# A change to a kernel

A Trainium2 kernel in raw Bass. Each change is traced through the code before it is run; then its result is given, and at the end why.

## The inputs

From the reference program:

~~~python
D_MODEL = 2048
BATCH = 1
SEQ = 256
DEPTH = 1
MIX_WIDTH = D_MODEL
DIFF_WIDTH = MIX_WIDTH // 2
MLA_WIDTH = MIX_WIDTH - DIFF_WIDTH
DIFF_HEAD_DIM = 64
DIFF_V_DIM = 2 * DIFF_HEAD_DIM
DIFF_HEADS = DIFF_WIDTH // DIFF_V_DIM
DIFF_ROT_DIM = DIFF_HEAD_DIM // 4
ROPE_THETA = 500000.0
LAMBDA_INIT_STD = 0.1
MLA_V_DIM = 128
MLA_HEADS = MLA_WIDTH // MLA_V_DIM
MLA_NOPE_DIM = 128
MLA_ROPE_DIM = 64
MLA_ROPE_THETA = 10000.0
Q_LORA_RANK = D_MODEL // 4
KV_LORA_RANK = D_MODEL // 8
D_FF = 4 * D_MODEL
Q_BLOCK = 128
NORM_EPS = 1e-6
N_MOD = 6
DIFF_Q_COLS = DIFF_HEADS * 2 * DIFF_HEAD_DIM
DIFF_K_COLS = DIFF_HEADS * 2 * DIFF_HEAD_DIM
DIFF_V_COLS = DIFF_HEADS * DIFF_V_DIM
IN_COLS = DIFF_Q_COLS + DIFF_K_COLS + DIFF_V_COLS + Q_LORA_RANK + KV_LORA_RANK + MLA_ROPE_DIM
HEAD_DIM = 64
A_Q_HEADS = 12
A_KV_HEADS = 4
A_GROUP = A_Q_HEADS // A_KV_HEADS
WINDOW = 128
BLOCK = 128
B_HEADS = 12
C_HEADS = 4
C_HEAD_DIM = 128
MEM_TOKENS = 256
N_BRANCHES = 3
EPS = 1e-6
def setup_inputs(seed=0):
    out = dict(first_inputs(seed))
    for name, value in second_inputs(seed + 1).items():
        if name != "x":
            out[name + "_2"] = value
    return out
def setup_inputs(seed=0):
    import zlib
    import numpy as np
    out = dict(_drawn_inputs(seed))
    spreads = {}
    factors = {'g_norm_mix': 8.0,
     'lambda_q1': 46.634,
     'lambda_k1': 64.0,
     'lambda_q2': 8.0,
     'lambda_k2': 8.0,
     'g_diff_sub': 7.286,
     'g_q_a': 8.0,
     'g_kv_a': 8.0,
     'g_norm_ffn': 3.498,
     'g_final': 2.795,
     'norm_gain_2': 7.348,
     'mem_norm_gain_2': 8.0,
     'q_gain_a_2': 8.0,
     'k_gain_a_2': 8.0,
     'sinks_a_2': 64.0,
     'q_gain_b_2': 8.0,
     'k_gain_b_2': 8.0,
     'q_gain_c_2': 8.0,
     'k_gain_c_2': 8.0}
    for name, (base, spread) in spreads.items():
        noise = np.random.default_rng([zlib.crc32(name.encode()), seed]).standard_normal(out[name].shape)
        drawn = base * np.exp(spread * noise) if base else spread * noise
        out[name] = __import__('jax').numpy.asarray(drawn.astype(out[name].dtype))
    for name, factor in factors.items():
        out[name] = (out[name] * factor).astype(out[name].dtype)
    return out
~~~

## The kernel

This version passes the check below. Parts that the changes do not touch are left out, as marked.

~~~python
from collections import deque
from contextlib import ExitStack
import numpy as np
import concourse.bass as bass
from concourse import mybir
F32 = mybir.dt.float32
F32R = mybir.dt.float32r
I32 = mybir.dt.int32
ALU = mybir.AluOpType
ACT = mybir.ActivationFunctionType
AX = mybir.AxisListType.X
P = 128
D = 2048
EPS = 1e-6
LAM0 = 0.8 - 0.6 * float(np.exp(-0.0))
NRAW, NSPLIT = 4, 3
MAGIC = 12582912.0
RSEED = float(0x5F3759DF)
TWO_PI = (6.28125, 1.93500518798828125e-3, 3.0199160510240e-7)
PI_CLAMP = 3.1415925
C_ID, C_ONE, C_U, C_REL, C_MASK, C_INV, C_END = 0, 128, 256, 512, 896, 1280, 1320
V_SHM, V_SCM, V_SHF, V_SCF, V_GM, V_GF, V_N2, V_MN = [16 * i for i in range(8)]
V_C, V_QA, V_KVA, V_SUB, V_QGA, V_KGA, V_QGB, V_KGB, V_QGC, V_KGC, V_GG, V_END = (
    128, 144, 148, 150, 151, 152, 153, 154, 155, 156, 157, 173)
class Queue:
    def __init__(self, sem):
        self.sem, self.n, self.items = sem, 0, []
    def put(self, fn, *waits, mark=True):
        flat = []
        for w in waits:
            flat += w if isinstance(w, list) else [w]
        self.items.append((flat, fn, self.sem if mark else None, 1))
        self.n += mark
        return (self.sem, self.n)
    def dma(self, out, in_, counter, *waits):
        flat = []
        for w in waits:
            flat += w if isinstance(w, list) else [w]
        counter[1] += 16
        self.items.append((flat, lambda e: e.dma_start(out, in_), counter[0], 16))
        return (counter[0], counter[1])
    def tok(self):
        return (self.sem, self.n)
    def run(self, eng):
        seen = {}
        for waits, fn, sem, by in self.items:
            for s, v in waits:
                if v > seen.get(id(s), 0):
                    eng.wait_ge(s, v)
                    seen[id(s)] = v
            ins = fn(eng)
            if sem is not None:
                ins.then_inc(sem, by)
class Bank:
    def __init__(self, ap):
        self.ap, self.free, self.busy = ap, [], False
    def release(self, tokens):
        self.free, self.busy = tokens, False
class Lhs:
    def __init__(self, hi, lo, n):
        self.hi, self.lo, self.ready, self.free = hi, lo, [None] * (n // 2), []
# ... lines 62 to 64 left out
def build(nc, ctx, a, out):
    def sb(name, shape, dt=F32, scope=ctx):
        return scope.enter_context(nc.sbuf_tensor(name, shape, dt))
    def sem(name):
        return ctx.enter_context(nc.semaphore(name))
    PE, AC, DV, PO = (Queue(sem(f"s_{n}")) for n in ("pe", "act", "dve", "pool"))
# ... lines 71 to 73 left out
    rows = [Bank(sb(f"row{i}", [P, 2, 512])) for i in range(3)]
# ... lines 75 to 80 left out
    cst = sb("cst", [P, C_END])
    vec = sb("vec", [P, V_END])
# ... lines 83 to 85 left out
    mv = sb("mv", [P, 2, 512])
    hn_sq = Bank(sb("hn_sq", [P, 1024]))
    trig = sb("trig", [P, 2, 80])
    SQ = [hn_sq]
    rot = [sb(f"rot{i}", [P, 128]) for i in range(4)]
    G = [ctx.enter_context(nc.psum_tensor(f"g{i}", [P, 512], F32)) for i in range(4)]
    gfree = [[], []]
    GB = [Bank(g) for g in G]
    S0, S1, T, O = (Bank(ctx.enter_context(nc.psum_tensor(n, [P, 512], F32))) for n in ("pS0", "pS1", "pT", "pO"))
    SB, TB, OB, SOB = [S0, S1], [T], [O], [S0, S1, O]
    ident = cst[:, C_ID:C_ID + 128]
    ones = cst[:, C_ONE:C_ONE + 128]
    tri = cst[:, C_U:C_U + 256]
    used = [0]
    def sm(n):
        used[0] += n
        assert used[0] <= 640
        return small[:, used[0] - n:used[0]]
# ... lines 104 to 107 left out
    def grab(ring):
        while all(b.busy for b in ring):
            yield
        b = nxt(ring)
        while b.busy:
            b = nxt(ring)
        b.busy = True
        return b
    def grab2(ring):
        while sum(not b.busy for b in ring) < 2:
# ... lines 118 to 127 left out
        while all(b.busy for b in ring):
# ... lines 129 to 146 left out
    raw_sem = [[sem(f"s_raw{i}"), 0] for i in range(NRAW)]
# ... lines 148 to 150 left out
    def load_to(i):
        while state["load"] < min(i, len(plan)):
            j = state["load"]
            kind, src, n, _ = plan[j]
            dst = raw[:, j % NRAW, 0:2 * n].rearrange("p (k n) -> p k n", k=2)
            landed[j] = SP.dma(dst, src.rearrange("(k p) n -> p k n", p=P), raw_sem[j % NRAW], raw_free[j % NRAW])
            state["load"] += 1
# ... lines 158 to 161 left out
        src = raw[:, j % NRAW, 0:2 * n]
# ... lines 163 to 177 left out
    def consume_to(i):
        while state["split"] < min(i, len(plan)):
            consume()
# ... lines 181 to 185 left out
    bg = deque()
    started, counts, t_of = set(), {}, {}
    def pump(n=1, width=2):
        for _ in range(n):
            live = 0
            for g in list(bg):
                if live < width or g in started:
                    started.add(g)
                    live += 1
                    if next(g, "end") == "end":
                        bg.remove(g)
# ... lines 197 to 199 left out
    def drain(width=2):
        while bg:
            pump(1, width)
            spare()
    def mark(name, tok):
        counts[name] = counts.get(name, 0) + 1
        t_of[name] = tok
# ... lines 207 to 209 left out
    def run(u, steps=1, width=2):
        par = state["unit"] % 2
        state["unit"] += 1
        lhs, n, K = u["lhs"], u["n"], u["K"]
        for b in GB[2 * par:2 * par + 2]:
            while b.busy:
                pump(1, 4)
            gfree[par] = gfree[par] + b.free
            b.free = []
        for i, j in enumerate(u["tiles"]):
            consume_to(ahead_of(j))
            s, t_lo = halves[j]
            pair = i + u["k_off"] // 2
            while lhs.ready[pair] is None:
                pump(1, 3)
            for kk in range(2):
                k = 2 * i + kk
                ka = k + u["k_off"]
                h = whi[:, s % NSPLIT, kk * n:kk * n + n]
                l = wlo[:, s % NSPLIT, kk * n:kk * n + n]
                for t in range(2):
                    o = G[2 * par + t][:, 0:n]
                    xh = lhs.hi[:, ka, t * P:t * P + P]
                    xl = lhs.lo[:, ka, t * P:t * P + P]
                    first, last = k == 0, k == K - 1
                    w = [t_lo, lhs.ready[pair]] + (gfree[par] if first else [])
                    PE.put(lambda e, o=o, x=xh, w=h, f=first: e.matmul(o, x, w, start=f, stop=False), w, mark=False)
                    PE.put(lambda e, o=o, x=xh, w=l: e.matmul(o, x, w, start=False, stop=False), mark=False)
                    tok = PE.put(lambda e, o=o, x=xl, w=h, f=last: e.matmul(o, x, w, start=False, stop=f),
                                 mark=kk == 1 and t == 1)
            read[s] = [tok]
            pump(steps, width)
        u["tok"], u["par"] = tok, par
        lhs.free = [tok]
        return par, tok
    nwt = [small[:, 0:32], small[:, 32:64], small[:, 64:96]]
    used[0] = 96
    def rsqrt(ss, n, scale, dst, *waits):
        v, y, t = (x[:, 0:n] for x in nwt)
        k = DV.put(lambda e: e.tensor_scalar(v, ss, scale, EPS, ALU.mult, ALU.add), *waits)
        k = DV.put(lambda e: e.tensor_scalar(y.bitcast(I32), v.bitcast(I32), -0.5, RSEED, ALU.mult, ALU.add), k)
        for i in range(3):
            o = dst if i == 2 else y
            k = DV.put(lambda e: e.tensor_tensor(t, v, y, ALU.mult), k)
            k = DV.put(lambda e: e.tensor_tensor(t, t, y, ALU.mult), k)
            k = DV.put(lambda e: e.tensor_scalar(t, t, -0.5, 1.5, ALU.mult, ALU.add), k)
            k = DV.put(lambda e, o=o: e.tensor_tensor(o, y, t, ALU.mult), k)
        return k
    def split_from(bank, n_k, scales, lhs, k0, tok, extra=()):
        for i in range(n_k):
            src = bank.ap[:, 256 * i:256 * i + 256]
# ... lines 261 to 263 left out
        for i in range(n_k):
            src = bank.ap[:, 256 * i:256 * i + 256]
            hi, lo = lhs.hi[:, k0 + i, :], lhs.lo[:, k0 + i, :]
            tl = DV.put(lambda e, o=lo, s=src, c=scales[i], h=hi: e.scalar_tensor_tensor(
                out=o, in0=s, scalar=c, in1=h.bitcast(F32), op0=ALU.mult, op1=ALU.subtract), th, lhs.free, *extra)
        bank.release([tl])
        lhs.ready[k0 // 2] = tl
    def turn_rows(bank, blocks, *waits):
        for i, src in enumerate(blocks):
            o = bank.ap[:, i * P:i * P + P]
            tok = PE.put(lambda e, o=o, s=src: e.transpose(o, s, ident), *waits, bank.free, mark=i == len(blocks) - 1)
        return tok
# ... lines 276 to 286 stand in the diff
    lhs_q, lhs_kv, lhs_f, lhs_yz, lhs_y = (Lhs(None, None, n) for n in (4, 2, 16, 16, 16))
    def mix(us, adas, first=0):
        built = []
        total = sum((k[1] if isinstance(k, tuple) else k) // 2 for *_, k, _ in us)
# ... lines 291 to 305 left out
    w_mkv, w_in, w_out = a["w_mem_kv_2"][0], a["w_in"][0], a["w_out"][0]
    u_mem = mix([(w_mkv, 0, 512, 16, lhs_mem), (w_mkv, 512, 512, 16, lhs_mem)], parts([0, 4, 1, 5]))
# ... lines 308 to 344 left out
    def gate_plan(j, b):
        u_g[j, b], = mix([(w2, 6156 + D * b + 512 * j, 512, 16, A_)], [])
    for b in range(3):
        gate_plan(0, b)
    for j in range(4):
        for b in range(3):
            if j:
                gate_plan(j, b)
# ... lines 353 to 359 stand in the diff
    ada_done = {}
    silu = sm(16)
    ready_c = {}
    def ada_part(src, t_in, c, k0):
        if k0 == 0:
            accs.append(nxt(acc))
# ... lines 366 to 381 stand in the diff
    def ada_token(c):
        while c not in ada_done:
            ada_reduce(*sums_due.popleft()[1])
        return ada_done[c]
    gate_bias = {}
    def ada_reduce(c, b):
# ... lines 388 to 404 stand in the diff
            t = DV.put(lambda e: e.tensor_tensor(dst, T.ap[:, 0:4], bias, ALU.add), tok, ready_c["vec"])
            if sec % 2:
                gcol = vec[:, (V_GM if sec == 1 else V_GF) + 4 * (c % 4):][:, 0:4]
                tf = DV.put(lambda e: e.scalar_tensor_tensor(out=dst, in0=dst, scalar=1.0, in1=gcol, op0=ALU.add,
                                                             op1=ALU.mult), t)
                ada_done[c] = tf
            else:
# ... lines 412 to 418 stand in the diff
        c = [sem(f"s_ld{len(misc)}"), 0]
# ... lines 420 to 444 stand in the diff
    k1 = DV.put(lambda e: e.scalar_tensor_tensor(out=ec, in0=ec, scalar=1.0, in1=cc, op0=ALU.add, op1=ALU.mult), k1)
    ready_c["silu"] = DV.put(lambda e: e.tensor_scalar(silu, ec, 0.5, None, ALU.mult), k1)
    k = DV.put(lambda e: e.tensor_scalar(vec[:, V_SUB:V_SUB + 1], vec[:, V_SUB:V_SUB + 1], 1.0 - LAM0, None,
                                         ALU.mult), k)
    k = DV.put(lambda e: e.tensor_scalar(vec[:, V_QGA:V_QGA + 1], vec[:, V_QGA:V_QGA + 1], 0.125, None, ALU.mult), k)
    k = DV.put(lambda e: e.tensor_scalar(vec[:, V_QGB:V_QGB + 1], vec[:, V_QGB:V_QGB + 1], 0.125, None, ALU.mult), k)
    k = DV.put(lambda e: e.tensor_tensor(vec[:, V_GG:V_GG + 16], vec[:, V_GG:V_GG + 16], vec[:, V_N2:V_N2 + 16],
# ... lines 452 to 530 stand in the diff
        n = 2 * segs
        ss, rr = st.ap[:, 0:n], st.ap[:, 16:16 + n]
        v = r.ap[:, :, off:off + segs * width].rearrange("p t (s w) -> p t s w", w=width)
        sq = sq_.ap[:, 0:n * width].rearrange("p (n w) -> p n w", w=width)
        for t in range(2):
            k = PO.put(lambda e, t=t: e.tensor_tensor(sq[:, segs * t:segs * t + segs], v[:, t], v[:, t], ALU.mult),
# ... lines 537 to 548 left out
    def mem_keys(r, tok):
        yield from heads_norm(r, 4, 128, tok)
        for j in range(2):
            b = yield from grab(SB)
            k = turn_rows(b, [r.ap[:, t, (2 * j + i) * P:(2 * j + i + 1) * P] for i in range(2) for t in range(2)], r.norm)
            yield
            k2 = AC.put(lambda e, b=b, j=j: e.activation(mkT[:, 2 * j:2 * j + 2, :].rearrange("p a b -> p (a b)"),
                                                    b.ap[:, :], ACT.Copy, scale=vec[:, V_KGC:V_KGC + 1]), k, t_vec)
            b.release([k2])
# ... lines 558 to 578 stand in the diff
            kk = 2 * j + i
            gcol, scol = mods[:, 16 * (sec + 1) + kk:][:, 0:1], mods[:, 16 * sec + kk:][:, 0:1]
            tt = DV.put(lambda e, i=i, g=gcol, s=scol: e.tensor_scalar(
                tm.ap[:, 256 * i:256 * i + 256], b.ap[:, 256 * i:256 * i + 256], g, s, ALU.mult, ALU.add),
# ... lines 583 to 586 left out
        th = AC.put(lambda e: e.activation(hi, tm.ap[:, :], ACT.Copy), tt, lhsA.free)
        yield
        tl = DV.put(lambda e: e.tensor_tensor(lo, tm.ap[:, :], hi.bitcast(F32), ALU.subtract), th, lhsA.free)
        tm.release([tl])
# ... lines 591 to 597 stand in the diff
    region2 = sb("region2", [P, 8192], F32, att)
    part = [region[:, 1024 * i:1024 * i + 1024].rearrange("p (t d) -> p t d", t=2) for i in range(6)]
    omla = region[:, 2048:4096].rearrange("p (t d) -> p t d", t=2)
    odiff = [region[:, 4096 + 1024 * j:5120 + 1024 * j].rearrange("p (t d) -> p t d", t=2) for j in range(2)]
    vm = region[:, 6144:8192].rearrange("p (t d) -> p t d", t=2)
    qnT = region[:, 8192:10240].rearrange("p (h q) -> p h q", h=8)
# ... lines 604 to 608 left out
    krT = hn_sq.ap[:, 0:256]
    lhs_q.hi, lhs_q.lo = lhsA.hi[:, 0:4, :], lhsA.lo[:, 0:4, :]
    lhs_kv.hi, lhs_kv.lo = lhsA.hi[:, 4:6, :], lhsA.lo[:, 4:6, :]
    def rope(x1, x2, segs, half, c0, tok):
        for t in range(2):
            cos = trig[:, t, c0:c0 + half].rearrange("p (a w) -> p a w", a=1).to_broadcast([P, segs, half])
# ... lines 615 to 621 stand in the diff
            k = PO.put(lambda e, r=r, v=v: e.tensor_tensor(v, r[2], r[3], ALU.add), ks)
        return k
    def normed(r, ks, n, d0, extra=()):
        ssq, rq = sm(2), sm(2)
        j = yield from grab(tmps)
        for t in range(2):
            k = AC.put(lambda e, t=t: e.activation(j.ap[:, 0:n], r.ap[:, t, 0:n], ACT.Square,
                                                   accum_out=ssq[:, t:t + 1]), ks, j.free, [AC.tok()])
# ... lines 630 to 640 left out
    def g_kvlat(r, ks):
        kr = rope(r.ap[:, :, 256:288].rearrange("p t (s w) -> p t s w", s=1),
                  r.ap[:, :, 288:320].rearrange("p t (s w) -> p t s w", s=1), 1, 32, 16, ks)
        kr = PO.put(lambda e: e.tensor_copy(r.ap[:, :, 320:384], r.ap[:, :, 256:320]), kr)
# ... lines 645 to 647 left out
        tok = turn_rows(b, [r.ap[:, t, 256:384] for t in range(2)], kr)
# ... lines 649 to 652 left out
    def latents_turned():
        for p in range(3):
            b = take(SB)
            lhs, c0, k0 = (lhs_q, V_QA + 2 * p, 2 * p) if p < 2 else (lhs_kv, V_KVA, 0)
# ... lines 657 to 659 left out
    def g_qk(r, ks, dst, h0, scale, name):
# ... lines 661 to 664 left out
        for p in range(2):
# ... lines 666 to 669 left out
            kk = AC.put(lambda e, o=o, b=b: e.activation(o, b.ap[:, :], ACT.Copy, scale=scale), tok, fence)
# ... lines 671 to 677 left out
    def diff_head(h):
# ... lines 679 to 691 left out
        for c, b in enumerate(bs):
            mc = m.ap[:, 2 * c:2 * c + 2]
            km = DV.put(lambda e, mc=mc, b=b: e.reduce_max(mc, b.ap[:, :].rearrange("p (a b) -> p a b", a=2), AX),
                        tok, m.free)
            km = DV.put(lambda e, mc=mc: e.tensor_scalar(mc, mc, -1.0, None, ALU.mult), km)
            for t in range(2):
                i = 2 * c + t
                ke = AC.put(lambda e, i=i, b=b, t=t: e.activation(
                    pb.ap[:, i, :], b.ap[:, 256 * t:256 * t + 256], ACT.Exp, bias=m.ap[:, i:i + 1],
                    accum_out=s.ap[:, i:i + 1]), km, pb.free, s.free)
            b.release([ke])
# ... lines 703 to 709 stand in the diff
            kt = DV.put(lambda e, t=t: e.scalar_tensor_tensor(out=pb.ap[:, t, :], in0=pb.ap[:, t, :],
                                                              scalar=s.ap[:, t:t + 1], in1=pb.ap[:, 2 + t, :],
                                                              op0=ALU.mult, op1=ALU.add), kt)
        s.release([kt])
        T = yield from grab(TB)
        tok = turn_rows(T, [pb.ap[:, t, P * i:P * i + P] for i in range(2) for t in range(2)], kt)
# ... lines 716 to 728 left out
        dst = odiff[j][:, :, P * hh:P * hh + P]
        k = DV.put(lambda e: e.tensor_copy(dst, O.ap[:, 0:256].rearrange("p (t d) -> p t d", t=2)), tok, fence)
        for t in range(2):
            ka = AC.put(lambda e, t=t: e.activation(O.ap[:, 256 + P * t:384 + P * t], O.ap[:, P * t:P * t + P], ACT.Square,
                                                    accum_out=ssd[:, 8 * j + 4 * t + hh:][:, 0:1]), tok, k)
# ... lines 734 to 763 left out
    def softmax_pv(b, tok, scale, vals, v0, dh, v_name, dst, d0, fold=None):
# ... lines 765 to 767 left out
        km = DV.put(lambda e: e.reduce_max(m.ap[:, 0:2], b.ap[:, :].rearrange("p (a b) -> p a b", a=2), AX),
                    tok, m.free)
        km = DV.put(lambda e: e.tensor_scalar(m.ap[:, 0:2], m.ap[:, 0:2], -scale, None, ALU.mult), km)
        for t in range(2):
            ke = AC.put(lambda e, t=t: e.activation(
                pb.ap[:, t, :], b.ap[:, 256 * t:256 * t + 256], ACT.Exp, bias=m.ap[:, t:t + 1], scale=scale,
                accum_out=s.ap[:, t:t + 1]), km, pb.free, s.free)
# ... lines 775 to 777 left out
        kr = DV.put(lambda e: e.reciprocal(s.ap[:, 0:2], s.ap[:, 0:2]), ke)
        if fold:
            kr = DV.put(lambda e: e.tensor_tensor(s.ap[:, 0:2], s.ap[:, 0:2], fold, ALU.mult), kr)
        T = yield from grab(TB)
        tok = turn_rows(T, [pb.ap[:, t, P * i:P * i + P] for i in range(2) for t in range(2)], ke)
# ... lines 783 to 806 left out
        t_of[id(dst), d0] = k
# ... lines 808 to 810 left out
        T = yield from grab(TB)
        w = [t_of[id(omla), P * h] for h in (2 * p, 2 * p + 1)]
        tok = turn_rows(T, [omla[:, t, (2 * p + i) * P:(2 * p + i + 1) * P] for i in range(2) for t in range(2)],
                        w)
# ... lines 815 to 817 left out
        par, tok = run(u, **kw)
        r = take(rows)
        return r, evac2(par, tok, u["n"], r.ap[:, :, 0:u["n"]], r.free)
    def sum_parts(u, i, dst, *waits):
        par, tok = u
        gfree[par] = [DV.put(lambda e, t=t: e.tensor_tensor(dst[:, t, :], G[2 * par + t][:, :],
                                                            part[i][:, t, :], ALU.add),
                             tok, t_of["part", i], *waits) for t in range(2)]
# ... lines 826 to 829 left out
        T = yield from grab(TB)
        tok = turn_rows(T, [r.ap[:, t, 192 * j:192 * j + P] for j in range(2) for t in range(2)], ks)
# ... lines 832 to 838 left out
        tok = turn_rows(T2, [r.ap[:, t, 384:512] for t in range(2)], kc)
# ... lines 840 to 848 left out
        T = yield from grab(TB)
        tok = turn_rows(T, [r.ap[:, t, 256 * j:256 * j + P] for j in range(2) for t in range(2)], ks)
# ... lines 851 to 867 left out
        r, ks = row_unit(u_q[2 * i], width=4)
        bg.appendleft(g_q(r, ks, i))
        r, ks = row_unit(u_q[2 * i + 1], steps=2, width=4)
# ... lines 871 to 874 left out
        par, tok = run(u_h0[i], width=3)
# ... lines 876 to 878 left out
    r, ks = row_unit(u_lat[0], width=3)
    bg.append(g_lat(r, ks))
    r, ks = row_unit(u_lat[1], width=3)
# ... lines 882 to 912 left out
    drain(width=4)
# ... lines 914 to 919 left out
    hn_sq.free = fence
# ... lines 921 to 924 left out
    def add_in(u, j, g, stats, g_tok, **kw):
        par, tok = run(u, **kw)
        toks, fr = [], []
        for t in range(2):
# ... lines 929 to 936 left out
            if stats:
                q = hn_sq.ap[:, 512 * t:512 * t + 512]
                ka = AC.put(lambda e, t=t, xc=xc, q=q: e.activation(q, xc, ACT.Square,
                                                                    accum_out=ssr[:, 4 * t + j:4 * t + j + 1]),
# ... lines 941 to 944 left out
    def norm_rows(dst, *waits):
        k = DV.put(lambda e: e.reduce_sum(dst, ssr.rearrange("p (t j) -> p t j", j=4), AX), *waits)
# ... lines 947 to 949 left out
    drain()
    k = norm_rows(rr1, [t_of["ssr", j] for j in range(4)])
    lhsA.ready = [None] * 8
    def chunk(jc):
        r = yield from grab(rows)
        xc = [xr[:, t, 512 * jc:512 * jc + 512] for t in range(2)]
        kr = [AC.put(lambda e: e.activation(r.ap[:, 0, :], xc[0], ACT.Copy, scale=rr1[:, 0:1]), k_rr, r.free, x_tok[jc]),
              DV.put(lambda e: e.tensor_scalar(r.ap[:, 1, :], xc[1], rr1[:, 1:2], None, ALU.mult), k_rr, r.free,
# ... lines 958 to 964 stand in the diff
        ada_token(c)
    for jc in range(4):
        bg.append(chunk(jc))
    gate_bias[5] = load(PO, gt[:, :], a["b_ada"][0:1, 5 * D:6 * D].to_broadcast([P, D]), [DV.tok()])
    ssg = sm(8)
    def final_chunk(j):
        for p in range(2):
            k0 = 4 * j + 2 * p
# ... lines 973 to 976 left out
        for t in range(2):
# ... lines 978 to 981 left out
            t_of["ssg"] = AC.put(lambda e, t=t, xc=xc, q=q: e.activation(q, xc, ACT.Square,
                                                                         accum_out=ssg[:, 4 * t + j:4 * t + j + 1]),
                                 k, [AC.tok()])
        hn_sq.free = [t_of["ssg"]]
    def relu2(r, ks, i):
        for p in range(2):
# ... lines 988 to 993 left out
            k0 = 4 * i + 2 * p
# ... lines 995 to 1021 left out
    drain()
# ... lines 1023 to 1029 left out
    xcnt = [sem("s_xf"), 0]
# ... lines 1031 to 1051 left out
    def z_unit(name, z0):
        u = u_2[name]
        n = u["n"]
        par, tok = run(u)
        fr = []
        for t in range(2):
            tm = idle(tmps)
            k = AC.put(lambda e, t=t, tm=tm: e.activation(tm.ap[:, 0:n], G[2 * par + t][:, 0:n], ACT.Tanh,
                                                          scale=r2h[:, t:t + 1]), tok, tm.free, t_r2)
# ... lines 1061 to 1069 left out
        par, tok = run(u)
        r = take(rows)
        return r, evac2(par, tok, u["n"], r.ap[:, :, 0:u["n"]], r.free, t_r2, scale=r2s)
    def turn_to(blocks, dsts, cols, names, *waits):
        for i in range(0, len(dsts), 2):
            nb = min(2, len(dsts) - i)
            T = yield from grab(TB)
            tok = turn_rows(T, [b for bl in blocks[i:i + nb] for b in bl], *waits)
# ... lines 1078 to 1109 left out
    def g_c(r, ks, h0, off, also=()):
        yield from heads_norm(r, 2, 128, ks, off)
        yield from turn_to([[r.ap[:, t, off + P * i:off + P * i + P] for t in range(2)] for i in range(2)],
                           [qcT[:, h0 + i, :] for i in range(2)], [vec[:, V_QGC:V_QGC + 1]] * 2, ["qcT"] * 2, r.norm)
        r.release([t_of["turned"], *also])
    fl, fe, ncol = sm(24), sm(24), sm(24)
    cq = sm(24)
# ... lines 1117 to 1123 stand in the diff
        kk = AC.put(lambda e: e.activation(fe, fe, ACT.Ln, bias=1.0), kk)
        return k, kk
    def g_f(k, kk):
        k = DV.put(lambda e: e.tensor_scalar(fl, fl, 0.0, None, ALU.min), k)
        k = DV.put(lambda e: e.tensor_tensor(fl, fl, fe, ALU.subtract), k, kk)
        t_of["nl"] = DV.put(lambda e: e.tensor_scalar(ncol, fl, -1.0, None, ALU.mult), k)
        T = yield from grab(TB)
        PE.put(lambda e: e.matmul(T.ap[:, 0:12], tri[:, 0:128], fl[:, 0:12], start=True, stop=True), k, T.free, mark=False)
        PE.put(lambda e: e.matmul(T.ap[:, 12:24], ones, fl[:, 0:12], start=True, stop=False), mark=False)
        tok = PE.put(lambda e: e.matmul(T.ap[:, 12:24], tri[:, 0:128], fl[:, 12:24], start=False, stop=True))
# ... lines 1134 to 1136 left out
    def causal_head(h, qt, kt, kv, vals, v_tok, z0, kind):
# ... lines 1138 to 1166 left out
        else:
            for n, (c0, w) in enumerate(maps):
                k = DV.put(lambda e, n=n, c0=c0, w=w: e.scalar_tensor_tensor(
                    out=sc[:, c0:c0 + w], in0=b.ap[:, c0:c0 + w], scalar=cq[:, 12 * n + h:12 * n + h + 1],
                    in1=cst[:, C_MASK + c0:C_MASK + c0 + w], op0=ALU.add, op1=ALU.add), tok, pb.free, t_of["cq"])
        b.release([k])
        for n, (c0, w) in enumerate(maps):
# ... lines 1174 to 1180 stand in the diff
        yield
        for n, (c0, w) in enumerate(maps):
            ke = AC.put(lambda e, n=n, c0=c0, w=w: e.activation(sc[:, c0:c0 + w], sc[:, c0:c0 + w], ACT.Exp,
                                                                bias=m.ap[:, n:n + 1], accum_out=s.ap[:, n:n + 1]),
                        km, s.free)
        ks = ke
# ... lines 1187 to 1192 left out
        kr = DV.put(lambda e: e.reciprocal(s.ap[:, 0:2], s.ap[:, 0:2]), ks)
        kr = DV.put(lambda e: e.tensor_tensor(s.ap[:, 0:2], s.ap[:, 0:2], r2h, ALU.mult), kr, t_r2)
        T = yield from grab(TB)
        tok = turn_rows(T, [sc[:, i * P:i * P + P] for i in range(3)], ke)
# ... lines 1197 to 1227 left out
        T = yield from grab(TB)
        tok = turn_rows(T, [z[:, t, (k0 + i) * P:(k0 + i + 1) * P] for i in range(2) for t in range(2)], w)
# ... lines 1230 to 1236 left out
        r, ks = unit2(f"a{i}")
        bg.append(g_a(r, ks, i))
    par, tok = run(u_2["va"])
    t_va = evac2(par, tok, 256, va, t_r2, fence, scale=r2s)
    drain(width=1)
# ... lines 1242 to 1245 left out
    r, ks = unit2("fc")
    drain()
# ... lines 1248 to 1252 left out
    r, ks = unit2("c1")
    bg.append(g_c(r, ks, 2, 0))
    for i in range(2):
        for n, dst, col, nm in (("q", qbT, V_QGB, "qbT"), ("k", kbT, V_KGB, "kbT")):
            r, ks = unit2(f"{n}b{i}")
            bg.append(g_b(r, ks, dst, 3 * i, col, nm))
        par, tok = run(u_2[f"vb{i}"])
        t_vb = evac2(par, tok, 384, vb[:, :, 384 * i:384 * i + 384], t_r2, fence, scale=r2s)
    drain()
# ... lines 1262 to 1265 left out
        par, tok = run(u)
        ks = [AC.put(lambda e, t=t: e.activation(b.ap[:, t, :], G[2 * par + t][:, :], ACT.Tanh, scale=r2h[:, t:t + 1]),
                     tok, b.free, t_r2) for t in range(2)]
        gfree[par] = ks
        b.tok = ks
# ... lines 1271 to 1275 left out
    drain()
    for p in range(3, 8):
        bg.append(turn_z(2 * p))
    drain()
# ... lines 1280 to 1285 left out
    xcnts = [[sem(f"s_xo{i}"), 0] for i in range(2)]
# ... lines 1287 to 1296 left out
        b.tok = PO.dma(b.ap[:, :, :], xf_dram.rearrange("(t p) d -> p t d", p=P)[:, :, 512 * j:512 * j + 512],
                       xcnts[j % 2], b.free, fence)
    load_xo(0)
    load_xo(1)
    for j in range(4):
        y = take(ys)
        for b in range(3):
# ... lines 1304 to 1309 left out
            k0 = (0, 6, 12)[b]
# ... lines 1311 to 1330 left out
    drain()
    ocnt = [sem("s_out"), 0]
    for j in range(4):
        par, tok = run(u_o2[j])
# ... lines 1335 to 1338 left out
        b.free = [SP.dma(out[0].rearrange("(t p) d -> p t d", p=P)[:, :, 512 * j:512 * j + 512], b.ap[:, :, :], ocnt,
                         [k])]
# ... lines 1341 to 1353 left out
    def _(eng):
        DV.run(eng)
    @block.gpsimd
    def _(eng):
        PO.run(eng)
# ... lines 1359 to 1369 stand in the diff
    c[:, C_ID:C_ID + 128] = np.eye(P)
    c[:, C_ONE:C_ONE + 128] = 1
    c[:, C_U:C_U + 256] = q <= k
    rel = q + 128 - k
    far = np.where((rel >= 0) & (rel < 128), rel, 1e30)
    mask = np.where(rel >= 0, 0.0, -1e30)
    c[:, C_REL:C_REL + 384] = np.concatenate([far[:, 128:], far], 1)
    c[:, C_MASK:C_MASK + 384] = np.concatenate([mask[:, 128:], mask], 1)
# ... lines 1378 to 1383 stand in the diff
    nc = bacc.Bacc("TRN2", target_bir_lowering=False, num_devices=1)
# ... lines 1385 to 1390 stand in the diff
    out = nc.dram_tensor("out_0", (1, 2 * P, D), F32, kind="ExternalOutput").ap()
    program(nc, args, out)
    r = run_bass_kernel_spmd(nc, [arrays], core_ids=[0])
    return r.results[0]["out_0"]
~~~

## The check

Each version is built for the chip and then run in the instruction-level simulator with its race detector on. The run must end, and the outputs must be finite and agree with the reference within bounds. A version can fail by a data race, a semaphore race, a deadlock, NaN or inf, wrong values, a read of memory that it has not written, or a refusal by the build. The simulator fills memory that was never written with NaN and refuses most reads of bytes that still belong to an earlier tile.

## Change 1, to the kernel above

~~~diff
--- before.py
+++ after.py
@@ -276,11 +276,8 @@
     def evac2(par, tok, n, dst, *waits, scale=None):
         s0 = 1.0 if scale is None else scale[0]
         t0 = AC.put(lambda e: e.activation(dst[:, 0, :], G[2 * par][:, 0:n], ACT.Copy, scale=s0), tok, *waits)
-        if scale is None:
-            t1 = DV.put(lambda e: e.tensor_copy(dst[:, 1, :], G[2 * par + 1][:, 0:n]), tok, *waits)
-        else:
-            t1 = DV.put(lambda e: e.tensor_scalar(dst[:, 1, :], G[2 * par + 1][:, 0:n], scale[1], None, ALU.mult),
-                        tok, *waits)
+        s1 = 1.0 if scale is None else scale[1]
+        t1 = AC.put(lambda e: e.activation(dst[:, 1, :], G[2 * par + 1][:, 0:n], ACT.Copy, scale=s1), tok, *waits)
         gfree[par] = [t0, t1]
         return [t0, t1]
     lhs_mem = Lhs(None, None, 16)
@@ -353,7 +350,7 @@
             u_br[j, b], = mix([(w_br[b], 512 * j, 512, br_k[b], Lhs(None, None, br_k[b]))], [])
     u_o2 = mix([(a["w_out_2"][0], 512 * i, 512, 16, lhs_y) for i in range(4)], [])
     early = ExitStack()
-    acc = [Bank(sb(f"acc{i}", [P, 2, 512], F32, early)) for i in range(2)]
+    acc = [Bank(sb(f"acc{i}", [P, 512], F32, early)) for i in range(2)]
     region = sb("region", [P, 11264], F32, early)
     start = ExitStack()
     accs, sums_due = deque(), deque()
@@ -366,16 +363,14 @@
         b = accs[-1]
         for kk in range(2):
             k = k0 + kk
-            w, o = src[:, 512 * kk:512 * kk + 512], b.ap[:, kk, :]
+            w, o = src[:, 512 * kk:512 * kk + 512], b.ap[:, :]
             s = silu[:, k:k + 1]
-            if k0 == 0:
-                b.tok = b.tok if kk else [None, None]
-                t = DV.put(lambda e, o=o, w=w, s=s: e.tensor_scalar(o, w, s, None, ALU.mult),
-                           t_in, ready_c["silu"], b.free)
+            if k == 0:
+                t = DV.put(lambda e, w=w, s=s: e.tensor_scalar(o, w, s, None, ALU.mult), t_in, ready_c["silu"], b.free)
             else:
-                t = DV.put(lambda e, o=o, w=w, s=s: e.scalar_tensor_tensor(
-                    out=o, in0=w, scalar=s, in1=o, op0=ALU.mult, op1=ALU.add), t_in, b.tok[kk])
-            b.tok[kk] = t
+                t = DV.put(lambda e, w=w, s=s: e.scalar_tensor_tensor(
+                    out=o, in0=w, scalar=s, in1=o, op0=ALU.mult, op1=ALU.add), t_in, b.tok)
+            b.tok = t
         if k0 == 14:
             sums_due.append((state["split"] + 4, (c, b)))
         return t
@@ -388,17 +383,13 @@
         T = take(TB)
         if c // 4 in (2, 5):
             j = c % 4
-            for i in range(2):
-                tok = PE.put(lambda e, i=i: e.matmul(T.ap[:, :], ones, b.ap[:, i, :], start=i == 0, stop=i == 1),
-                             b.tok, T.free, t_cst)
+            tok = PE.put(lambda e: e.matmul(T.ap[:, :], ones, b.ap[:, :], start=True, stop=True), b.tok, T.free, t_cst)
             dst = gt[:, 512 * j:512 * j + 512]
             ada_done[c] = DV.put(lambda e: e.tensor_tensor(dst, T.ap[:, :], dst, ALU.add), tok, gate_bias[c // 4])
         else:
             for m in range(4):
-                for i in range(2):
-                    tok = PE.put(lambda e, i=i, m=m: e.matmul(T.ap[:, m:m + 1], b.ap[:, i, P * m:P * m + P],
-                                                              ones[:, 0:1], start=i == 0, stop=i == 1),
-                                 b.tok, T.free, t_cst)
+                tok = PE.put(lambda e, m=m: e.matmul(T.ap[:, m:m + 1], b.ap[:, P * m:P * m + P], ones[:, 0:1],
+                                                     start=True, stop=True), b.tok, T.free, t_cst)
             sec = {0: 0, 1: 1, 3: 2, 4: 3}[c // 4]
             c4 = 16 * sec + 4 * (c % 4)
             dst, bias = mods[:, c4:c4 + 4], vec[:, c4:c4 + 4]
@@ -412,7 +403,6 @@
                 ada_done[c] = t
         T.release([ada_done[c]])
         b.free = [tok]
-    vrow = region[:, 10240:10496]
     gt = region[:, 0:2048]
     misc = []
     def load(q, dst, src, *waits):
@@ -420,25 +410,12 @@
         misc.append(c)
         return q.dma(dst, src, c, *waits)
     t_cst = load(AC, cst[:, :], a["const_tile"])
-    v1, v2 = [sem("s_v1"), 0], [sem("s_v2"), 0]
-    srcs = [a["b_ada"][0:1, D * q:D * q + D] for q in (0, 1, 3, 4)]
-    srcs += [a[n] for n in ("g_norm_mix", "g_norm_ffn", "norm_gain_2", "mem_norm_gain_2")]
-    for i, src in enumerate(srcs):
-        t_v1 = AC.dma(vrow[16 * i:16 * i + 16, 0:128], src.rearrange("a (r c) -> (a r) c", c=P), v1)
-    for name, r0 in (("c", V_C), ("g_q_a", V_QA), ("g_kv_a", V_KVA), ("g_diff_sub", V_SUB), ("q_gain_c_2", V_QGC),
-                     ("k_gain_c_2", V_KGC)):
-        n = a[name].shape[1] // P
-        t_v2 = AC.dma(vrow[r0 - 128:r0 - 128 + n, 128:256], a[name].rearrange("a (r c) -> (a r) c", c=P), v2)
-    t_v2 = AC.dma(vrow[V_GG - 128:V_GG - 112, 128:256], a["g_final"].rearrange("(r c) -> r c", c=P), v2)
-    for name, r0 in (("q_gain_a_2", V_QGA), ("k_gain_a_2", V_KGA), ("q_gain_b_2", V_QGB), ("k_gain_b_2", V_KGB)):
-        for half in range(2):
-            t_v2 = AC.dma(vrow[r0 - 128:r0 - 127, 128 + 64 * half:192 + 64 * half], a[name], v2)
-    k = PE.put(lambda e: e.transpose(T.ap[:, 0:128], vrow[:, 0:128], ident), t_v1, t_cst)
-    nv = V_END - 128
-    k = PE.put(lambda e: e.transpose(T.ap[:, 128:V_END], vrow[0:nv, 128:256], cst[0:nv, C_ID:C_ID + nv]), t_v2)
-    k = DV.put(lambda e: e.tensor_copy(vec[:, :], T.ap[:, 0:V_END]), k)
-    T.free = [k]
-    ready_c["vec"] = k
+    t_cols = load(AC, vec[:, :], a["columns"])
+    xs = region[:, 6144:10240].rearrange("p (t d) -> p t d", t=2)
+    ms = region[:, 0:4096].rearrange("p (t d) -> p t d", t=2)
+    mem_rows = a["mem_2"][0].rearrange("(t p) d -> p t d", p=P)
+    t_m = [load(AC, ms[:, :, D // 2 * q:D // 2 * (q + 1)], mem_rows[:, :, D // 2 * q:D // 2 * (q + 1)]) for q in range(2)]
+    k = ready_c["vec"] = t_cols
     cc = vec[:, V_C:V_C + 16]
     ec = sm(16)
     k1 = AC.put(lambda e: e.activation(ec, cc, ACT.Tanh, scale=0.5), k)
@@ -452,79 +429,79 @@
                                          ALU.mult), k)
     t_vec = DV.put(lambda e: e.tensor_scalar(vec[:, V_QGC:V_QGC + 1], vec[:, V_QGC:V_QGC + 1], 128.0 ** -0.5, None,
                                              ALU.mult), k)
-    xs = region[:, 6144:10240].rearrange("p (t d) -> p t d", t=2)
-    ms = region[:, 0:4096].rearrange("p (t d) -> p t d", t=2)
     lhs_mem.hi = sb("lhsM_hi", [P, 16, 256], F32R, start)
     lhs_mem.lo = sb("lhsM_lo", [P, 16, 256], F32R, start)
-    t_x = load(AC, xs[:, :, :], a["x"][0].rearrange("(t p) d -> p t d", p=P))
-    t_m = load(AC, ms[:, :, :], a["mem_2"][0].rearrange("(t p) d -> p t d", p=P))
+    load_to(2)
     posi = small[:, used[0]:used[0] + 2].bitcast(I32)
     used[0] += 2
-    pcnt = [sem("s_pos"), 0]
-    for t in range(2):
-        t_pos = AC.dma(posi[:, t:t + 1], a["positions"][0, t * P:t * P + P].rearrange("(p a) -> p a", a=1), pcnt)
-    lamv = region[:, 10496:10752].rearrange("p (a b) -> p a b", a=4)
-    lcnt = [sem("s_lam"), 0]
-    for i, n in enumerate(("lambda_q1", "lambda_k1", "lambda_q2", "lambda_k2")):
-        t_lam = AC.dma(lamv[:, i, :], a[n].to_broadcast([P, 64]), lcnt)
-    sink = sm(12)
-    t_sink = load(AC, sink, a["sinks_a_2"].to_broadcast([P, 12]))
-    bfor = sm(12)
-    t_bfor = load(AC, bfor, a["b_forget_2"].to_broadcast([P, 12]))
+    t_pos = load(AC, posi, a["position_columns"])
+    rowv = region[:, 10496:10776]
+    t_rows = load(AC, rowv, a["short_rows"].to_broadcast([P, 280]))
+    lamv = rowv[:, 0:256].rearrange("p (a b) -> p a b", a=4)
+    sink, bfor = sm(12), sm(12)
+    t_x = load(AC, xs[:, :, :], a["x"][0].rearrange("(t p) d -> p t d", p=P))
     posf, ang = sm(2), sm(80)
-    red = [region[:, 10752:10832], region[:, 10832:10912]]
-    inv = cst[:, C_INV:C_INV + 40]
-    k = DV.put(lambda e: e.tensor_copy(posf, posi), t_pos)
-    for t in range(2):
-        k = DV.put(lambda e, t=t: e.tensor_scalar(ang[:, 40 * t:40 * t + 40], inv, posf[:, t:t + 1], None, ALU.mult),
-                   k, t_cst)
-    k = DV.put(lambda e: e.tensor_scalar(red[0][:, :], ang, float(1 / (2 * np.pi)), MAGIC, ALU.mult, ALU.add), k)
-    k = DV.put(lambda e: e.tensor_scalar(red[0][:, :], red[0][:, :], MAGIC, None, ALU.subtract), k)
-    for c in TWO_PI:
-        k = DV.put(lambda e, c=c: e.scalar_tensor_tensor(out=ang, in0=red[0][:, :], scalar=-c, in1=ang, op0=ALU.mult,
-                                                         op1=ALU.add), k)
-    k = DV.put(lambda e: e.tensor_scalar(ang, ang, PI_CLAMP, -PI_CLAMP, ALU.min, ALU.max), k)
-    k = DV.put(lambda e: e.tensor_scalar(red[1][:, :], ang, -1.0, None, ALU.mult), k)
-    k = DV.put(lambda e: e.tensor_tensor(red[1][:, :], red[1][:, :], ang, ALU.max), k)
-    k = DV.put(lambda e: e.tensor_scalar(red[1][:, :], red[1][:, :], -1.0, float(np.pi / 2), ALU.mult, ALU.add), k)
-    for src, off in ((red[1][:, :], 0), (ang, 1)):
-        for t in range(2):
-            t_trig = AC.put(lambda e, s=src, t=t, o=off: e.activation(trig[:, t, 8 * o:8 * o + 8],
-                                                                    s[:, 40 * t:40 * t + 8], ACT.Sin), k)
-            t_trig = AC.put(lambda e, s=src, t=t, o=off: e.activation(trig[:, t, 16 + 32 * o:48 + 32 * o],
-                                                                    s[:, 40 * t + 8:40 * t + 40], ACT.Sin), k)
+    red = [region[:, 10784:10864], region[:, 10864:10944]]
     lsum, nlam = sm(2), sm(1)
-    for i in range(2):
-        k = DV.put(lambda e, i=i: e.tensor_tensor(lamv[:, 2 * i, :], lamv[:, 2 * i, :], lamv[:, 2 * i + 1, :], ALU.mult),
-                   t_lam)
-        k = DV.put(lambda e, i=i: e.reduce_sum(lsum[:, i:i + 1], lamv[:, 2 * i, :], AX), k)
-    k = AC.put(lambda e: e.activation(lsum, lsum, ACT.Exp), k)
-    k = DV.put(lambda e: e.tensor_tensor(nlam, lsum[:, 1:2], lsum[:, 0:1], ALU.subtract), k)
-    t_nlam = DV.put(lambda e: e.tensor_scalar(nlam, nlam, -LAM0, None, ALU.add), k)
+    def angles():
+        inv = cst[:, C_INV:C_INV + 40]
+        k = DV.put(lambda e: e.tensor_copy(posf, posi), t_pos)
+        for t in range(2):
+            k = DV.put(lambda e, t=t: e.tensor_scalar(ang[:, 40 * t:40 * t + 40], inv, posf[:, t:t + 1], None, ALU.mult),
+                       k, t_cst)
+        k = DV.put(lambda e: e.tensor_scalar(red[0][:, :], ang, float(1 / (2 * np.pi)), MAGIC, ALU.mult, ALU.add), k)
+        k = DV.put(lambda e: e.tensor_scalar(red[0][:, :], red[0][:, :], MAGIC, None, ALU.subtract), k)
+        for c in TWO_PI:
+            k = DV.put(lambda e, c=c: e.scalar_tensor_tensor(out=ang, in0=red[0][:, :], scalar=-c, in1=ang, op0=ALU.mult,
+                                                             op1=ALU.add), k)
+        k = DV.put(lambda e: e.tensor_scalar(ang, ang, PI_CLAMP, -PI_CLAMP, ALU.min, ALU.max), k)
+        k = DV.put(lambda e: e.tensor_scalar(red[1][:, :], ang, -1.0, None, ALU.mult), k)
+        k = DV.put(lambda e: e.tensor_tensor(red[1][:, :], red[1][:, :], ang, ALU.max), k)
+        k = DV.put(lambda e: e.tensor_scalar(red[1][:, :], red[1][:, :], -1.0, float(np.pi / 2), ALU.mult, ALU.add), k)
+        for src, off in ((red[1][:, :], 0), (ang, 1)):
+            for t in range(2):
+                t_trig = AC.put(lambda e, s=src, t=t, o=off: e.activation(trig[:, t, 8 * o:8 * o + 8],
+                                                                        s[:, 40 * t:40 * t + 8], ACT.Sin), k)
+                t_trig = AC.put(lambda e, s=src, t=t, o=off: e.activation(trig[:, t, 16 + 32 * o:48 + 32 * o],
+                                                                        s[:, 40 * t + 8:40 * t + 40], ACT.Sin), k)
+        t_of["trig"] = t_trig
+    def lam():
+        for i in range(2):
+            k = DV.put(lambda e, i=i: e.tensor_tensor(lamv[:, 2 * i, :], lamv[:, 2 * i, :], lamv[:, 2 * i + 1, :], ALU.mult),
+                       t_rows)
+            k = DV.put(lambda e, i=i: e.reduce_sum(lsum[:, i:i + 1], lamv[:, 2 * i, :], AX), k)
+        k = AC.put(lambda e: e.activation(lsum, lsum, ACT.Exp), k)
+        k = DV.put(lambda e: e.tensor_tensor(nlam, lsum[:, 1:2], lsum[:, 0:1], ALU.subtract), k)
+        t_nlam = DV.put(lambda e: e.tensor_scalar(nlam, nlam, -LAM0, None, ALU.add), k)
+        t_of["nlam"] = t_nlam
+        DV.put(lambda e: e.tensor_copy(sink, rowv[:, 256:268]), t_rows)
+        t_of["rows"] = DV.put(lambda e: e.tensor_copy(bfor, rowv[:, 268:280]), t_rows)
     ssx, ssm, rx, rm = sm(4), sm(4), sm(2), sm(2)
-    consume_to(4)
-    for src, ss, tl in ((ms, ssm, t_m), (xs, ssx, t_x)):
+    def row_norms(src, tl, ss, r_, name):
         for t in range(2):
             for q in range(2):
-                kx = AC.put(lambda e, t=t, q=q, src=src, ss=ss: e.activation(
-                    hn_sq.ap[:, :], src[:, t, 1024 * q:1024 * q + 1024], ACT.Square,
-                    accum_out=ss[:, 2 * t + q:2 * t + q + 1]), tl, [AC.tok()])
-    hn_sq.free = [kx]
+                kx = AC.put(lambda e, t=t, q=q: e.activation(hn_sq.ap[:, :], src[:, t, 1024 * q:1024 * q + 1024],
+                                                             ACT.Square, accum_out=ss[:, 2 * t + q:2 * t + q + 1]),
+                            tl, [AC.tok()])
+                yield
+        hn_sq.free = [kx]
+        k = DV.put(lambda e: e.reduce_sum(r_, ss.rearrange("p (t q) -> p t q", q=2), AX), kx)
+        t_of[name] = rsqrt(r_, 2, 1.0 / D, r_, k)
+        if name == "rx":
+            for t in range(2):
+                t_of["xs"] = PO.put(lambda e, t=t: e.tensor_scalar(xs[:, t, :], xs[:, t, :], rx[:, t:t + 1], None,
+                                                                   ALU.mult), t_of["rx"])
+                yield
     def mem_turned(j):
         b = yield from grab(SOB)
-        tok = turn_rows(b, [ms[:, t, (2 * j + i) * P:(2 * j + i + 1) * P] for i in range(2) for t in range(2)], t_m, t_cst)
+        tok = turn_rows(b, [ms[:, t, (2 * j + i) * P:(2 * j + i + 1) * P] for i in range(2) for t in range(2)], t_m[j // 4],
+                        t_cst)
         yield
         split_from(b, 2, [vec[:, V_MN + 2 * j + i:V_MN + 2 * j + i + 1] for i in range(2)], lhs_mem, 2 * j, tok,
                    [t_vec])
     for j in range(8):
         bg.append(mem_turned(j))
-    pump(3, 3)
-    for ss, r_ in ((ssm, rm), (ssx, rx)):
-        k = DV.put(lambda e, ss=ss, r_=r_: e.reduce_sum(r_, ss.rearrange("p (t q) -> p t q", q=2), AX), kx)
-        k = rsqrt(r_, 2, 1.0 / D, r_, k)
-    t_rm = k
-    for t in range(2):
-        t_xs = PO.put(lambda e, t=t: e.tensor_scalar(xs[:, t, :], xs[:, t, :], rx[:, t:t + 1], None, ALU.mult), k)
+    bg.append(row_norms(ms, t_m, ssm, rm, "rm"))
     def heads_norm(r, segs, width, tok, off=0):
         st = yield from grab(hns)
         sq_ = yield from grab(SQ)
@@ -558,21 +535,27 @@
             ready_c["mkT"] = k2
             yield
         r.release([k])
-    par, tok = run(u_mem[0])
+    par, tok = run(u_mem[0], width=3)
+    drain()
     r = take(rows)
-    ks = evac2(par, tok, 512, r.ap, t_rm, r.free, scale=(rm[:, 0:1], rm[:, 1:2]))
+    ks = evac2(par, tok, 512, r.ap, t_of["rm"], r.free, scale=(rm[:, 0:1], rm[:, 1:2]))
     bg.append(mem_keys(r, ks))
+    bg.append(row_norms(xs, t_x, ssx, rx, "rx"))
+    angles()
+    lam()
     par, tok = run(u_mem[1])
-    t_of["mv"] = evac2(par, tok, 512, mv, t_rm, scale=(rm[:, 0:1], rm[:, 1:2]))
+    t_of["mv"] = evac2(par, tok, 512, mv, t_of["rm"], scale=(rm[:, 0:1], rm[:, 1:2]))
     consume_to(state["split"] + 1)
     for c in (0, 4, 1, 5):
         ada_token(c)
+    while "xs" not in t_of:
+        pump()
     def modulated(j, src, src_tok, sec, ready=None):
         cs = [4 * sec + (sec // 2) * 4 + j // 2, 4 * sec + (sec // 2) * 4 + 4 + j // 2]
         while any(c not in ada_done for c in cs):
             yield
         b = yield from grab(SOB)
-        tok = turn_rows(b, src, src_tok)
+        tok = turn_rows(b, src, src_tok())
         yield
         tm = yield from grab(tmps)
         for i in range(2):
@@ -591,7 +574,7 @@
         lhsA.ready[j] = tl
     for j in range(8):
         bg.append(modulated(j, [xs[:, t, (2 * j + i) * P:(2 * j + i + 1) * P] for i in range(2) for t in range(2)],
-                            [t_xs], 0))
+                            lambda: t_of["xs"], 0))
     fence = [PE.tok(), AC.tok(), DV.tok(), PO.tok()]
     start.close()
     att = ExitStack()
@@ -615,7 +598,7 @@
             sin = trig[:, t, c0 + half:c0 + 2 * half].rearrange("p (a w) -> p a w", a=1).to_broadcast([P, segs, half])
             r = [x[:, 0:segs * half].rearrange("p (s w) -> p s w", w=half) for x in rot]
             u, v = x1[:, t], x2[:, t]
-            w = [tok, t_trig, [PO.tok()]]
+            w = [tok, t_of["trig"], [PO.tok()]]
             ks = [PO.put(lambda e, o=o, i0=i0, i1=i1: e.tensor_tensor(o, i0, i1, ALU.mult), *w)
                   for o, i0, i1 in ((r[0], u, cos), (r[1], v, sin), (r[2], v, cos), (r[3], u, sin))]
             PO.put(lambda e, r=r, u=u: e.tensor_tensor(u, r[0], r[1], ALU.subtract), ks)
@@ -703,7 +686,7 @@
         m.release([ke])
         yield
         k = DV.put(lambda e: e.reciprocal(s.ap, s.ap), ke)
-        k = DV.put(lambda e: e.tensor_scalar(s.ap[:, 2:4], s.ap[:, 2:4], nlam, None, ALU.mult), k, t_nlam)
+        k = DV.put(lambda e: e.tensor_scalar(s.ap[:, 2:4], s.ap[:, 2:4], nlam, None, ALU.mult), k, t_of["nlam"])
         for t in range(2):
             kt = DV.put(lambda e, t=t: e.tensor_scalar(pb.ap[:, 2 + t, :], pb.ap[:, 2 + t, :], s.ap[:, 2 + t:3 + t], None,
                                                        ALU.mult), k)
@@ -958,7 +941,7 @@
                      x_tok[jc])]
         for p in range(2):
             yield from modulated(2 * jc + p, [r.ap[:, t, 256 * p + P * i:256 * p + P * i + P] for i in range(2)
-                                              for t in range(2)], kr, 2)
+                                              for t in range(2)], lambda: kr, 2)
         r.release([PE.tok()])
     k_rr = k
     for c in range(12, 20):
@@ -1117,7 +1100,7 @@
     def forget(r, ks):
         for t in range(2):
             k = DV.put(lambda e, t=t: e.tensor_tensor(fl[:, 12 * t:12 * t + 12], r.ap[:, t, 0:12], bfor, ALU.add),
-                       ks, t_bfor)
+                       ks, t_of["rows"])
         kk = DV.put(lambda e: e.tensor_scalar(fe, fl, -1.0, None, ALU.mult), k)
         kk = DV.put(lambda e: e.tensor_tensor(fe, fe, fl, ALU.max), kk)
         kk = AC.put(lambda e: e.activation(fe, fe, ACT.Exp, scale=-1.0), kk)
@@ -1174,7 +1157,7 @@
             km = DV.put(lambda e, n=n, c0=c0, w=w: e.reduce_max(m.ap[:, n:n + 1], sc[:, c0:c0 + w], AX), k, m.free)
         if kind == "a":
             km = DV.put(lambda e: e.tensor_scalar(m.ap[:, 0:2], m.ap[:, 0:2], sink[:, h:h + 1], -1.0, ALU.max, ALU.mult),
-                        km, t_sink)
+                        km, t_of["rows"])
             km = DV.put(lambda e: e.tensor_scalar(m.ap[:, 2:4], m.ap[:, 0:2], sink[:, h:h + 1], None, ALU.add), km)
         else:
             km = DV.put(lambda e: e.tensor_scalar(m.ap[:, 0:2], m.ap[:, 0:2], -1.0, None, ALU.mult), km)
@@ -1359,11 +1342,8 @@
     @block.tensor
     def _(eng):
         PE.run(eng)
-NAMES = ["x", "c", "positions", "w_ada", "b_ada", "g_norm_mix", "w_in", "lambda_q1", "lambda_k1", "lambda_q2",
-         "lambda_k2", "g_diff_sub", "g_q_a", "w_q_b", "g_kv_a", "w_kv_b", "w_out", "g_norm_ffn", "w_ff1", "w_ff2",
-         "g_final", "mem_2", "norm_gain_2", "mem_norm_gain_2", "w_in_2", "b_forget_2", "q_gain_a_2", "k_gain_a_2",
-         "sinks_a_2", "q_gain_b_2", "k_gain_b_2", "q_gain_c_2", "k_gain_c_2", "w_mem_kv_2", "w_branch_a_2",
-         "w_branch_b_2", "w_branch_c_2", "w_out_2"]
+NAMES = ["x", "w_ada", "b_ada", "w_in", "w_q_b", "w_kv_b", "w_out", "w_ff1", "w_ff2", "g_final", "mem_2", "w_in_2",
+         "w_mem_kv_2", "w_branch_a_2", "w_branch_b_2", "w_branch_c_2", "w_out_2"]
 def const_tile():
     c = np.zeros((P, C_END), np.float32)
     q, k = np.arange(P)[:, None], np.arange(256)[None, :]
@@ -1378,6 +1358,18 @@
     c[:, C_INV:C_INV + 8] = 1 / 500000.0 ** (np.arange(0, 16, 2) / 16)
     c[:, C_INV + 8:C_INV + 40] = 1 / 10000.0 ** (np.arange(0, 64, 2) / 64)
     return c
+def vectors(v):
+    b = np.reshape(v["b_ada"], (6, 16, P))
+    rows = [b[0], b[1], b[3], b[4]]
+    rows += [np.reshape(v[n], (-1, P)) for n in ("g_norm_mix", "g_norm_ffn", "norm_gain_2", "mem_norm_gain_2", "c",
+                                                 "g_q_a", "g_kv_a", "g_diff_sub")]
+    rows += [np.tile(np.reshape(v[n], (1, 64)), (1, 2)) for n in ("q_gain_a_2", "k_gain_a_2", "q_gain_b_2",
+                                                                  "k_gain_b_2")]
+    rows += [np.reshape(v[n], (-1, P)) for n in ("q_gain_c_2", "k_gain_c_2", "g_final")]
+    short = [np.reshape(v[n], (1, -1)) for n in ("lambda_q1", "lambda_k1", "lambda_q2", "lambda_k2", "sinks_a_2",
+                                                 "b_forget_2")]
+    return {"columns": np.ascontiguousarray(np.concatenate(rows, 0).T), "short_rows": np.concatenate(short, 1),
+            "position_columns": np.ascontiguousarray(np.reshape(v["positions"], (2, P)).T)}
 def kernel(**inputs):
     import concourse.bacc as bacc
     from concourse.bass_utils import run_bass_kernel_spmd
@@ -1385,6 +1377,7 @@
     arrays, args = {}, {}
     given = {n: np.ascontiguousarray(inputs[n]) for n in NAMES}
     given["const_tile"] = const_tile()
+    given.update(vectors(inputs))
     for name, v in given.items():
         arrays[f"in_{name}"] = v
         args[name] = nc.dram_tensor(f"in_{name}", v.shape, mybir.dt.from_np(v.dtype), kind="ExternalInput").ap()
~~~

### Trace

1. The diff, in order.
   - `evac2`: the second half moves from DV to AC.
   - `acc` shrinks to [P, 512]; `ada_part` chains all 16 k into it; `ada_reduce` uses one matmul per output.
   - The `vrow` transposes give way to one DMA of `columns` into `vec`; `xs`/`ms` are declared earlier and mem arrives in two halves `t_m`.
   - Positions, lambdas, sinks and forget biases arrive through `posi` and `rowv` (region 10496:10776); `red` moves to 10784:10944.
   - `angles`, `lam` and `row_norms` become functions, the last a generator writing `hn_sq`.
   - The unit sequence: `run(u_mem[0], width=3)`, `drain()`, `mem_keys`, `row_norms(xs...)`, then `run(u_mem[1])`.
   - Tokens are renamed through `t_of`; `modulated` takes a callable.
   - Host side: `vectors`, shorter `NAMES`.

2. `evac2`. t0 and t1 both wait `tok` and the caller's waits, and `gfree[par] = [t0, t1]` still guards both G banks. ScalarE may read PSUM and write SBUF, and a [P,1] scale is a legal pointer operand. This closes.

3. Accumulator. Does the first k start clean? At k0=0, kk=0, k=0: `tensor_scalar` writes 512 columns, waiting `t_in`, silu and `b.free`, and sets `b.tok`. k=1 waits that token, reads o and writes o. Middle k=8 and last k=15 do the same, so each read-after-write on VectorE has its semaphore, which the Trainium skill's VectorE page requires. `ada_reduce` then waits `b.tok`, the end of the chain, and its single matmul starts and stops. The sum is the same as the two halves added before. Closed.

4. `vec`. Row counts: 4×16 = 64, four gains of 16 give 128, c gives 144, g_q_a 4 gives 148, g_kv_a 2 gives 150, g_diff_sub gives 151, four tiled gains 155, two C gains 157, g_final 173 = V_END. Each matches its V_ constant. `k = ready_c["vec"] = t_cols`, so AC's Tanh and the DV scalings wait for the DMA. `T.free` is no longer set there, and nothing now uses T at that point. Closed.

5. Short rows. 4×64 + 12 + 12 = 280, matching 10496:10776. `lam` writes `sink` and `bfor` on DV after `t_rows`, and `t_of["rows"]` is the later of two DV tokens, so it covers both. `posi[p, t]` is positions[128t + p], as before. `red` ends at 10944, below 11264, and starts past `rowv`. Closed.

6. mem halves. `mem_turned(j)` reads columns 256j to 256j+255: j=0..3 lies in 0..1023 and waits `t_m[0]`; j=4..7 waits `t_m[1]`. `row_norms(ms, t_m, ...)` passes a list, which `put` flattens. `drain()` before `evac2` ensures `t_of["rm"]` exists. Closed.

7. `t_of["xs"]`. It appears after the t=0 scaling, before t=1. Could `modulated` read too early a token? `row_norms` stands ahead of it in `bg`, is already started, and emits t=1 on its next step; `src_tok()` is evaluated later in the pass and picks up t=1's token. POOL counts then cover both scalings. Closed.

8. `hn_sq`. Who shares it? `SQ = [hn_sq]`, and `heads_norm` does `sq_ = yield from grab(SQ)`, then PO writes `sq = sq_.ap[:, 0:n * width]`. For `mem_keys`, segs=4, n=8, width=128: all 1024 columns. `row_norms` writes `hn_sq.ap[:, :]`, the same 1024 columns, from AC, waiting only `tl, [AC.tok()]`. It never grabs the bank, tests `busy` or waits `hn_sq.free`.
   The first instance (ms) is finished by `drain()` before any `heads_norm`, so it has no competitor.

9. The second instance. `bg.append(mem_keys(r, ks))` is followed at once by `bg.append(row_norms(xs, t_x, ssx, rx, "rx"))`. Between them and the pumps, `angles()` and `lam()` queue Sin and Exp on AC, which wait on DV and not on PO. Then `run(u_mem[1])` pumps with width=2 after each of its 8 tiles.
   - First pump: `live` admits both generators. `mem_keys` takes `hn_sq` (busy becomes True) and emits two PO squares that wait for the `evac2` tokens. `row_norms` next emits AC Square t=0, q=0 over the same bytes.
   - Second and third pumps: AC Square q=1, then t=1 q=0, while `heads_norm` is still going.
   - Fourth pump: the last Square; on the next step `hn_sq.free = [kx]`, which also overwrites the bank's tokens while it may be held.

10. Is there an order by another route? The PO squares wait for AC's evacuations; the AC Squares come later in AC's queue than those, so both become ready after the same point, given `t_x`. Here AC would be ordered behind the PO writes and the DV reduction only if the waits of the AC instructions ahead of the first Square in AC's queue covered that reduction, directly or through another engine. The printed part of `heads_norm` puts squares on PO; lines 537 to 548, holding the reduction and its yields, are left out. The only printed AC work of `mem_keys` is the `mkT` activation, which comes after `heads_norm` and a yield, so after the first pump. Weight splits emitted by the consumer are also left out, but those ahead of the first Square are emitted before the first pump, so they wait for nothing that `mem_keys` emits. The Trainium skill's overview states that engines run in parallel and synchronise only through semaphores, so unsynced access to the same memory is a hazard. Nothing printed supplies the semaphore.

11. What the removed code held. Formerly all eight Squares were queued before `heads_norm` existed, and `hn_sq.free = [kx]` made PO wait for the last. That wait now covers only the ms instance when `mem_keys` grabs the bank.

12. Weighing. Operands, counts and renamed tokens close. The one open fault is `hn_sq`, written by AC in `row_norms(xs...)` while POOL writes it and the norm reduction reads it for `mem_keys`, unordered. A detector flags that pair before any wrong `rx` or key norm reaches an output. The remaining doubt is the hidden body of `heads_norm`. The forecast is a data race.

Verdict before the run: it fails with a data race (chance of passing: 17 in 100).

### Result

The version failed with a data race.

~~~text
RaceCondition: Single-core race (core 0)
WRITE(hn_sq) without proper synchronization with prior op WRITE(hn_sq) which is Pool instruction #6, but this WRITE is only synchronized with Pool instructions through #4.
Prior Instruction I-9879 :  PL TensorTensor wait:S[s_act]>=32 out=[dt.float32@hn_sq_set:[[1024, 128], [1, 512]]] in=[dt.float32@row0_set:[[1024, 128], [1, 512]], dt.float32@row0_set:[[1024, 128], [1, 512]]] op=AluOpType.mult  update:S[s_pool]++1
Current Instruction I-1864 : ACT Activation wait:S[s_act]>=42 out=[dt.float32@hn_sq_set:[[1024, 128], [1, 1024]], dt.float32@small_set+239:[[640, 128], [1, 1]]] in=[dt.float32@region_set+6144:[[11264, 128], [1, 1024]], 0, 1, 0] func=ActivationFunctionType.Square  update:S[s_act]++1
~~~

## Trying a fix

Steps 8 to 11 found this fault. Pool #6 (I-9879) is the first `heads_norm` square; I-1864, reading `region_set+6144` and accumulating at `small_set+239`, is the first x Square, covered only through Pool #4. `row_norms` must grab `hn_sq`, wait for its tokens and release it.

~~~diff
--- before.py
+++ after.py
@@ -479,11 +479,12 @@
     ssx, ssm, rx, rm = sm(4), sm(4), sm(2), sm(2)
     def row_norms(src, tl, ss, r_, name):
+        held = yield from grab(SQ)
         for t in range(2):
             for q in range(2):
                 kx = AC.put(lambda e, t=t, q=q: e.activation(hn_sq.ap[:, :], src[:, t, 1024 * q:1024 * q + 1024],
                                                              ACT.Square, accum_out=ss[:, 2 * t + q:2 * t + q + 1]),
-                            tl, [AC.tok()])
+                            tl, [AC.tok()], held.free)
                 yield
-        hn_sq.free = [kx]
+        held.release([kx])
         k = DV.put(lambda e: e.reduce_sum(r_, ss.rearrange("p (t q) -> p t q", q=2), AX), kx)
         t_of[name] = rsqrt(r_, 2, 1.0 / D, r_, k)
~~~

If `mem_keys` holds `hn_sq`, the x norms yield until it is released, and each Square then waits for the tokens left on the bank. The memory norms find it free. The loop on `"xs" not in t_of` keeps pumping, so the delay should not stall emission. The risk lies in the left-out part of `heads_norm`, which likely releases the bank with its reduction's token, and in a second race among the other moved loads. Chance of passing: 84 in 100.

The patched version passed the check.

The pass confirms that grabbing `hn_sq`, waiting for its tokens and releasing it cures the race; it does not test the grab and the wait apart, and the patched version was not run on a chip. The try marked the bank's release inside `heads_norm`, with its reduction's token, as likely. The loop on `"xs"` ended, so the bank is released; which token it leaves stands in left-out lines, and the pass shows only that the detector found the Squares ordered by it. Given up is the overlap of the x Squares with the key norm's use of `hn_sq`; a scratch buffer of their own would keep it.

## Why change 1 failed

The skill's overview says that engines synchronise only through semaphores and calls unsynced access a real hazard, so a chip could lose Pool's squares and get wrong key norms (not run). Before change 1, all eight Squares were queued ahead of `heads_norm`, and `hn_sq.free = [kx]` passed on the last one's token. A token left behind orders later users only; it does not make its writer wait for the present holder.

The trace in hindsight. The forecast was right, by the real cause. Steps 8 and 9 decided it: no grab of `hn_sq`, then the first pump emitting both writers. Step 12 is false in "wrong `rx`": `rx` is reduced from `ss`, filled by `accum_out` from `xs`, so overwriting `hn_sq` cannot spoil it; the key norm is what is exposed. Step 10 rested on the left-out end of `heads_norm`; the message settles that no hidden wait joined ACT to that Pool square. Step 7 reaches a true end by a false account of the failing version: by step 9's count of 8 pumps, `row_norms` emits both scalings on its fifth and sixth steps and ends on its seventh, inside `run(u_mem[1])`, so it no longer stands in `bg` when the `modulated` generators are appended, and `t_of["xs"]` already holds the t=1 token. In the patched version the grab can delay those steps. The run showed no second fault.

To carry over. When straight-line work on a shared scratch buffer becomes a generator run beside others, check that its writes are ordered after the present holder's last use, here by taking the buffer's lock and waiting for its free tokens, and not only that it leaves a token behind. A buffer of its own needs no such order.
